# A change to a kernel

A Trainium2 kernel in raw Bass. Each change is traced through the code before it is run; then its result is given, and at the end why.

## The inputs

From the reference program:

~~~python
D_MODEL = 1024
BATCH = 1
SEQ = 256
DEPTH = 1
HEAD_DIM = 64
MIX_WIDTH = D_MODEL
ATT_HEADS = 8
GDN_HEADS = 8
ATT_WIDTH = ATT_HEADS * HEAD_DIM
GDN_WIDTH = GDN_HEADS * HEAD_DIM
MOBA_BLOCK = 256
MOBA_TOPK = 3
MOBA_QCHUNK = 32
GDN_CHUNK = 64
CONV_WIDTH = 4
D_FF = 4 * D_MODEL
REL_BUCKETS = 32
REL_MAX_EXACT = 16
REL_MAX_DIST = 128
EPS = 1e-6
IN_SIZES = [ATT_WIDTH, ATT_WIDTH, ATT_WIDTH, 3 * GDN_WIDTH, GDN_WIDTH, GDN_HEADS, GDN_HEADS]
IN_COLS = sum(IN_SIZES)
CONV_WIDTH_2 = D_MODEL
CONV_K = 3
RET_HEADS = 4
RET_QK_DIM = D_MODEL // RET_HEADS
RET_V_DIM = 2 * RET_QK_DIM
RET_QK = RET_HEADS * RET_QK_DIM
RET_V = RET_HEADS * RET_V_DIM
CHUNK = 128
ROPE_BASE = 10000.0
D_FF_2 = -(-8 * D_MODEL // (3 * 256)) * 256
IN_SIZES_2 = (CONV_WIDTH_2, CONV_WIDTH_2, CONV_WIDTH_2, RET_QK, RET_QK, RET_V, RET_V, D_MODEL, D_MODEL)
N_IN = sum(IN_SIZES_2)
_drawn_inputs = setup_inputs
def setup_inputs(seed=0):
    out = dict(first_inputs(seed))
    for name, value in second_inputs(seed + 1).items():
        if name != "x":
            out[name + "_2"] = value
    return out
def setup_inputs(seed=0):
    import zlib
    import numpy as np
    out = dict(_drawn_inputs(seed))
    spreads = {}
    factors = {'g_ret_2': 6.306, 'g_ffn_2': 3.732}
    for name, (base, spread) in spreads.items():
        noise = np.random.default_rng([zlib.crc32(name.encode()), seed]).standard_normal(out[name].shape)
        drawn = base * np.exp(spread * noise) if base else spread * noise
        out[name] = __import__('jax').numpy.asarray(drawn.astype(out[name].dtype))
    for name, factor in factors.items():
        out[name] = (out[name] * factor).astype(out[name].dtype)
    return out
~~~

## The kernel

This version passes the check below. Parts that the changes do not touch are left out, as marked.

~~~python
import math
from contextlib import ExitStack
import numpy as np
import concourse.bass as bass
from concourse import mybir
F32 = mybir.dt.float32
FR = mybir.dt.float32r
ALU = mybir.AluOpType
ACT = mybir.ActivationFunctionType
AXX = mybir.AxisListType.X
EPS = 1e-6
S = 256
# ... lines 13 to 23 left out
BASE = 8
# ... lines 25 to 30 left out
def table_gdn():
    i = np.arange(128)[:, None]
    j = np.arange(128)[None, :]
    same = i // BASE == j // BASE
    parts = [(i <= j).astype(np.float32), -(i < j).astype(np.float32), np.ones((128, 128), np.float32),
             (same & (i < j)).astype(np.float32), same.astype(np.float32), (i % BASE == j).astype(np.float32),
# ... lines 37 to 40 left out
    half[:, 192:256] = np.tile(same[0:64, 0:64], (2, 1))
# ... lines 42 to 105 left out
for _n, _w in (("pre_mix", 8), ("pre_mlp", 8), ("g_mix", 8), ("g_ffn", 8), ("conv1", 48), ("conv2", 24),
               ("g_ret", 16), ("A_log", 8), ("dt_bias", 8), ("dec_f", 4), ("dec_b", 4), ("gdn_w", 64)):
    SM[_n] = (_at, _w)
    _at += _w
NSM = _at
class Line:
    def __init__(self, sem):
        self.sem, self.at, self.strict = sem, {}, False
    def begin(self, e):
        self.e, self.n, self.met, self.arrivals = e, 0, {}, {}
    def tick(self, *names):
        self.n += 1
        for name in names:
            self.at[name] = self.n
        return 1
    def mark(self, name):
        self.at[name] = self.n
    def wait_ge(self, by, name):
        value = by.at[name] if self.strict else by.at.get(name, 1)
        if value and self.met.get(by, 0) < value:
            self.met[by] = value
            self.e.wait_ge(by.sem, value)
    def wait_dma(self, sem, value=16):
        if self.arrivals.get(sem, 0) < value:
            self.arrivals[sem] = value
            self.e.wait_ge(sem, value)
# ... lines 132 to 138 left out
def rep(a, m):
    return a.unsqueeze(1).broadcast_to([128, m, a.shape[1]])
def cols(c):
    return slice(c * 512, c * 512 + 512)
def heads(a):
    return a.rearrange("p (h n) -> p h n", n=64)
# ... lines 145 to 158 left out
def memory(nc, top):
    M = Memory()
    def sb(stack, name, shape, dt=F32):
        return stack.enter_context(nc.sbuf_tensor("t_" + name, shape, dt))
    M.banks = top.enter_context(nc.psum_tensor("banks", [128, 8, 512], F32))
    M.bank = [M.banks[:, i, :] for i in range(8)]
    M.raw = sb(top, "raw", [128, RR, U])
    M.wh = sb(top, "wh", [128, HR, U], FR)
    M.wl = sb(top, "wl", [128, HR, U], FR)
    M.hx = sb(top, "hx", [128, 8, 2, S], FR)
    M.hh, M.hl = M.hx[:, :, 0, :], M.hx[:, :, 1, :]
    M.x = sb(top, "x", [128, 2, D])
    M.xt = sb(top, "xt", [128, 2, D])
    M.ident = sb(top, "ident", [128, 128])
    M.small = sb(top, "small", [128, 256])
    st = M.st = sb(top, "st", [128, 128])
    M.half = sb(top, "half", [128, 128])
    hold = sb(top, "hold", [128, 2048])
    M.wbc = hold[:, 0:1024]
    M.rest = M.wbc.rearrange("p (i n) -> p i n", i=2)
    M.junk, M.junk2 = hold[:, 1024:1536], hold[:, 1536:2048]
    M.ms, M.mp, M.part, M.xpart = st[:, 0:2], st[:, 2:4], st[:, 4:8], st[:, 8:12]
    M.lg, M.sp = st[:, 16:24], st[:, 24:32]
    M.mv, M.rs = st[:, 40:44].rearrange("p (n w) -> p n w", w=2), st[:, 44:46]
    with ExitStack() as p1:
        cin = M.cin = sb(p1, "cin", [128, 12, S + 3])
        cout = M.cout = sb(p1, "cout", [128, 12, S])
        tm = M.tm = sb(p1, "tm", [128, 2, 1536])
        kb = M.kb = sb(p1, "kb", [128, 2, 512])
        M.dU = sb(p1, "dU", [128, 16, 128])
        M.AT = hold[:].rearrange("p (s n) -> p s n", n=128)
        tab = M.tab = sb(p1, "tab", [128, 10, 128])
        gs = M.gs = sb(p1, "gs", [128, 256])
        cin1 = cin[:].rearrange("p a b -> p (a b)")
        cout1 = cout[:].rearrange("p a s -> p (a s)")
        M.ng8 = kb[:, 0, 0:384]
        M.X = cin1[:, 0:1024].rearrange("p (s n) -> p s n", s=16)
        M.sq = cin1[:, 0:2048]
        M.zz = cin1[:, 2048:3072].rearrange("p (t n) -> p t n", t=2)
        M.nearby = M.xt[:].rearrange("p t (s n) -> p (t s) n", n=128)
        M.XT = M.xt[:, 0, :].rearrange("p (s n) -> p s n", n=64)
        fold = tab[:, 7:10, :].rearrange("p a n -> p (a n)")
        M.levels = [fold[:, 64 * l:64 * l + 64] for l in range(len(LEVELS))]
        M.same64, M.eye64 = fold[:, 192:256], fold[:, 256:320]
# ... lines 203 to 209 stand in the diff
        M.sa1, M.eb1, M.sn = gs[:, 0:16], gs[:, 16:32], gs[:, 32:48]
        M.ea, M.beta, M.graw, M.gcum = gs[:, 48:56], gs[:, 56:72], gs[:, 72:88], gs[:, 88:104]
        M.eg, M.kdx, M.rn, M.so = gs[:, 104:120], gs[:, 120:136], gs[:, 136:168], gs[:, 176:192]
        M.ab_ = M.ng8[:, 0:128].rearrange("p (s i) -> p s i", i=BASE)
        M.xc = M.ng8[:, 128:256].rearrange("p (s i) -> p s i", i=BASE)
        M.pr = M.ng8[:, 256:384].rearrange("p (s i) -> p s i", i=BASE)
        M.co = M.sq[:, 1024:2048]
        M.Ug = [heads(kb[:, g, :]) for g in range(2)]
        M.zt = cout1[:, 0:1024].rearrange("p (c n) -> p c n", c=2)
        M.vn, M.S1 = tm[:, 1, 0:512], tm[:, 1, 512:768]
        M.o_all = M.sq[:, 0:1024].rearrange("p (c n) -> p c n", c=2)
        M.qs, M.r1 = M.sq[:, 1024:1536], M.sq[:, 1536:2048]
        M.osq = kb[:].rearrange("p c n -> p (c n)")
        with ExitStack() as pa:
            M.qT = sb(pa, "qT", [128, 4, S])
            M.kTa = sb(pa, "kTa", [128, 4, S])
            M.va = sb(pa, "va", [128, 2, 512])
            M.P = sb(pa, "P", [128, 2, 384])
            M.PT = sb(pa, "PT", [128, 2, 384])
            M.T = sb(pa, "T", [128, 2, 384])
            M.oh, M.ng = M.PT[0:32, 0, :], M.PT[0:8, 1, :]
            M.rb, M.rrow = M.va[0:32, 0, 0:8], M.va[0:8, 1, 0:384]
            def four(own, other):
                return [own[:, 0, :], own[:, 1, :], other[:, 0:384], other[:, 384:768]]
            M.Ps, M.PTs, M.Ts = four(M.P, cin1[:, 1024:1792]), four(M.PT, cout1[:, 0:768]), four(M.T, M.xt[:, 1, :])
    with ExitStack() as p2:
        M.up = sb(p2, "up", [128, 2, 512])
        M.tail = sb(p2, "tail", [128, 2, 512])
        M.rl = sb(p2, "rl", [128, 2, 512])
        M.sqb = sb(p2, "sqb", [128, 2, 512])
        M.mh = sb(p2, "mh", [128, 6, S], FR)
        M.ml = sb(p2, "ml", [128, 6, S], FR)
    with ExitStack() as p3:
        M.ya = sb(p3, "ya", [128, 2, D])
        M.Dm = sb(p3, "Dm", [128, 4, 512])
        M.vv = sb(p3, "vv", [128, 2, 512])
        with ExitStack() as pc:
# ... lines 247 to 256 left out
        M.gt = sb(p3, "gt", [128, 4, S])
        M.rt = sb(p3, "rt", [128, 2, 512])
        M.ry = sb(p3, "ry", [128, 4, S])
        M.rh = sb(p3, "rh", [128, 4, S], FR)
        M.rlo = sb(p3, "rlo", [128, 4, S], FR)
        M.sg = sb(p3, "sg", [128, 2, 2, 512])
        M.gh = sb(p3, "gh", [128, 8, S], FR)
        M.gl_ = sb(p3, "gl_", [128, 8, S], FR)
        M.bn = sb(p3, "bn", [128, 2, 8])
    with ExitStack() as p4:
        M.gl = sb(p4, "gl", [128, 2, 512])
        M.gsum = sb(p4, "gsum", [128, 2, 512])
        M.usum = sb(p4, "usum", [128, 2, 512])
        M.gtail = sb(p4, "gtail", [128, 2, 512])
        M.utail = sb(p4, "utail", [128, 2, 512])
        M.fh = sb(p4, "fh", [128, 4, S], FR)
        M.fl = sb(p4, "fl", [128, 4, S], FR)
    return M
def build(nc, A, out):
    with ExitStack() as top:
        M = memory(nc, top)
        PE, AC, DV, PO = (Line(top.enter_context(nc.semaphore(n + "_done"))) for n in ("pe", "act", "dve", "pool"))
        raw_in = [top.enter_context(nc.semaphore(f"raw_in{i}")) for i in range(RR)]
        LD = {n: top.enter_context(nc.semaphore("in_" + n)) for n in (
            "x0", "x1", "small", "ident", "tab", "onehot", "neg", "rbT", "scr", "skew", "post_mix", "post_mlp",
            "dist", "rope", "g_final", *(f"T{h}" for h in range(8)))}
        s_out = top.enter_context(nc.semaphore("out_written"))
        at = {}
        H, W = (M.hh, M.hl), (M.wh, M.wl)
        bank, st, gs, tab, ident = M.bank, M.st, M.gs, M.tab, M.ident
        acc = [[0, 1], [2, 3]]
        TAPS = [("tap", a, 3) for a in range(8)]
        def par(name):
            a, w = SM[name]
            return M.small[:, a:a + w]
        def tensor(e):
# ... lines 293 to 304 left out
            def drain(b, by, name):
                free[b] = (by, name)
# ... lines 307 to 312 left out
            def transpose(o, i):
                q.wait_dma(LD["ident"])
                return e.transpose(o, i, ident[:])
            def b_unit(tile, arrived, by, name, kind="B", to=None, mid=None, halved=False):
# ... lines 317 to 328 left out
                for n_, (c, k, n) in enumerate(order):
                    if halved and n_ == 8 * nt:
                        q.wait_ge(DV, ("lo", i, 0))
                    elif halved and n_ == 12 * nt:
# ... lines 333 to 401 left out
            def a_pair(name, act, arrived, ks, outs, hooks={}, ahead=0):
# ... lines 403 to 410 left out
                for t, n_ in order:
# ... lines 412 to 424 left out
                    elif kk == 1 and n == 2 and c == 1:
# ... lines 426 to 455 left out
            def between(g, drains):
# ... lines 457 to 459 left out
                for t in range(2):
# ... lines 461 to 471 left out
                    for k in range(8):
                        q.wait_ge(DV, ("lo", i0 + k // 4))
                        for n, (a, w) in enumerate(((0, 0), (0, 1), (1, 0))):
# ... lines 475 to 480 left out
                            elif n == 2 and k == 7:
# ... lines 482 to 485 left out
            b = take("bias", 0)
            opened(b)
            q.wait_dma(LD["onehot"])
            q.wait_dma(LD["rbT"])
            e.matmul(bank[b][0:8, 0:384], M.rb, M.oh, start=True, stop=True).then_inc(q.sem, q.tick("bias"))
# ... lines 491 to 493 left out
            b_unit("ab", x_in, AC, "ab", "Z", to=1, halved=True)
            def gates():
                b = take("gates")
                opened(b)
                q.wait_ge(AC, "ab")
                transpose(bank[b][:, 0:128], M.ab[:, 0:128])
                transpose(bank[b][:, 128:256], M.ab[:, 128:256]).then_inc(q.sem, q.tick("gates"))
                drain(b, DV, "eb")
            def token_major(w):
                for c in range(2):
                    b = take(("tm", w, c), 2 * w + c if w < 2 else None)
                    opened(b)
                    for a in range(4):
                        q.wait_ge(AC, ("silu", 2 * w + a // 2))
                        m = transpose(bank[b][:, a * 128:a * 128 + 128], M.cout[:, 4 * w + a, c * 128:c * 128 + 128])
                    m.then_inc(q.sem, q.tick(("tm", w, c)))
                    drain(b, AC, ("sq" if w < 2 else "tm", w, c))
            def queries_and_keys():
                token_major(0)
                token_major(1)
            for u in range(6):
                b_unit(("conv", u), x_in, AC, ("cin", u), halved=u == 0,
                       mid=gates if u == 0 else queries_and_keys if u == 5 else None)
                if u == 1:
                    b = take("sums")
                    opened(b)
                    q.wait_dma(LD["tab"])
                    q.wait_ge(DV, "graw")
                    e.matmul(bank[b][:, 0:16], M.triu, M.graw, start=True, stop=True)
                    e.matmul(bank[b][:, 16:32], M.ones, M.graw, start=True, stop=True).then_inc(q.sem, q.tick("sums"))
                    drain(b, DV, "kdx0")
                elif u == 3:
                    for g in range(4):
                        b = take(("decay", g), g)
                        opened(b)
                        for i in range(4):
                            s = 4 * g + i
# ... lines 531 to 537 stand in the diff
                for w, (src, name) in enumerate(((M.tm[:, c, 512:1024], ("nk", c)), (M.kb[:, c, :], ("kb", c)),
                                                 (M.tm[:, c, 0:512], ("nq", c)))):
                    b = take(("kT", c, w))
                    opened(b)
                    q.wait_ge(DV, name)
                    for a in range(4):
                        m = transpose(bank[b][:, a * 128:a * 128 + 128], src[:, a * 128:a * 128 + 128])
                    m.then_inc(q.sem, q.tick(("kT", c, w)))
                    drain(b, AC, ("kT", c, w))
            b_unit(("qk", 1), x_in, AC, ("qk", 1))
            def att_scores(p):
                bs = [take(("S", 2 * p + w)) for w in range(2)]
                q.wait_ge(AC, ("qk", 3))
                for b in bs:
                    opened(b)
                for w, b in enumerate(bs):
                    r = slice(64 * w, 64 * w + 64)
                    e.matmul(bank[b][:, 0:128], M.qT[r, p, 0:128], M.kTa[r, p, 0:128], start=True, stop=True)
                for w, b in enumerate(bs):
                    r = slice(64 * w, 64 * w + 64)
                    e.matmul(bank[b][:, 128:384], M.qT[r, p, 128:256], M.kTa[r, p, :], start=True,
                             stop=True).then_inc(q.sem, q.tick(("S", 2 * p + w)))
                    drain(b, DV, ("P", 2 * p + w))
            def att_turn(p):
                for h in (2 * p, 2 * p + 1):
                    b = take(("Pt", h))
                    opened(b)
                    q.wait_ge(DV, ("Pn", h))
                    for i in range(3):
                        m = transpose(bank[b][:, i * 128:i * 128 + 128], M.Ps[h % 4][:, i * 128:i * 128 + 128])
                    m.then_inc(q.sem, q.tick(("Pt", h)))
                    drain(b, AC, ("PT", h))
            def att_out(p):
                b = take(("PV", p), 3)
                opened(b)
                q.wait_ge(AC, ("PT", 2 * p + 1))
                q.wait_ge(AC, ("va", 1))
# ... lines 575 to 602 left out
            for i in range(2):
                opened(i)
                e.matmul(bank[i][:], M.same, M.sq[:, i * 512:i * 512 + 512], start=True,
# ... lines 606 to 626 left out
            for l in range(len(LEVELS)):
                for g in range(2):
# ... lines 629 to 635 left out
                    drain(b, DV, ("Ug", l, g))
# ... lines 637 to 646 left out
                for g in range(2):
                    b = take(("R", l, g))
                    opened(b)
                    q.wait_ge(DV, ("Ug", l, g))
                    if l:
                        q.wait_ge(AC, ("XT", l, g))
                    for i in range(8):
                        u, x = lambda p: M.Ug[g][p, i, :], lambda p: M.XT[p, 8 * g + i, :]
# ... lines 655 to 694 left out
            def after_state():
# ... lines 696 to 708 left out
                for h in range(8):
                    m = e.matmul(bank[b][:, h * 64:h * 64 + 64], M.dU[:, h, :], M.vn[:, h * 64:h * 64 + 64],
# ... lines 711 to 739 left out
            def last_outputs():
# ... lines 741 to 743 left out
                for h in range(8):
                    m = e.matmul(bank[b][:, h * 64:h * 64 + 64], M.dU[:, 8 + h, :], M.vn[:, h * 64:h * 64 + 64],
# ... lines 746 to 783 left out
            for i in range(4):
                wide_unit(("xc", i), x_mix2, DV, ("gcv", i))
                wide_unit(("gc", i), x_mix2, DV, ("gcs0", i), pair=0)
# ... lines 787 to 939 left out
        def scalar(e):
# ... lines 941 to 966 left out
            def square_of(a, o, name):
                q.wait_ge(q, "junk")
                e.activation(M.junk, a, ACT.Square, scale=1.0 / 32, accum_out=o).then_inc(q.sem, q.tick(name, "junk"))
# ... lines 970 to 976 left out
            def scale_x(g, t):
                q.wait_ge(PO, ("rstd", g, t))
                e.activation(M.xt[:, t, cols(1)], M.x[:, t, cols(1)], ACT.Copy,
                             scale=M.ms[:, t:t + 1]).then_inc(q.sem, q.tick(("xn", g, t, 1)))
            def turn_x(g, w):
                for k in range(8):
                    b = at["turn", g, k // 2]
                    q.wait_dma(LD["small"])
                    q.wait_ge(PE, ("turn", g, k // 2))
                    e.activation(M.hh[:, k, :], bank[b][:, k % 2 * S:k % 2 * S + S], ACT.Copy,
                                 scale=w[:, k:k + 1]).then_inc(q.sem, q.tick(("xh", g, k)))
            def leading_of_x(g, t, k, w):
# ... lines 989 to 992 left out
                e.activation(M.hh[:, k, t * 128:t * 128 + 128], bank[at["turn", g, t, p]][:, c], ACT.Copy,
                             scale=w[:, k:k + 1]).then_inc(q.sem, q.tick(("xh", g, t, k)))
# ... lines 995 to 1019 left out
            e.dma_start(ident[:], A["ident"]).then_inc(LD["ident"], 16)
            e.dma_start(M.small[:, 0:NSM], A["small"]).then_inc(LD["small"], 16)
            for t in range(2):
                q.wait_dma(LD[f"x{t}"])
# ... lines 1024 to 1026 left out
            turn_x("in", par("pre_mix"))
# ... lines 1028 to 1031 left out
            cw = par("conv1").rearrange("p (a k) -> p a k", k=4)
# ... lines 1033 to 1039 left out
                    q.wait_ge(PE, ("tm", w, c))
                    e.copy(M.tm[:, c, w * 512:w * 512 + 512], bank[b][:]).then_inc(q.sem, q.tick(("tm", w, c)))
                    if w < 2:
                        for name in TAPS:
                            q.wait_ge(DV, name)
                        o = (c * 2 + w) * 512
                        e.activation(M.sq[:, o:o + 512], bank[b][:], ACT.Square).then_inc(
                            q.sem, q.tick(("sq", w, c)))
            for u in range(6):
                next_unit()
                if u == 5:
                    token_major(0)
                    token_major(1)
                elif u == 0:
                    q.wait_ge(DV, "sn0")
                    e.activation(M.sn, M.sn, ACT.Exp).then_inc(q.sem, q.tick("sn1"))
                    q.wait_ge(DV, "eb")
                    e.activation(M.eb1, M.eb1, ACT.Exp, scale=-1.0).then_inc(q.sem, q.tick("eb1"))
                    q.wait_dma(LD["small"])
                    e.activation(M.ea, par("A_log"), ACT.Exp).then_inc(q.sem, q.tick("ea"))
                    q.wait_ge(q, "sn1")
                    e.activation(M.sn, M.sn, ACT.Ln, bias=1.0).then_inc(q.sem, q.tick("sn2"))
                q.wait_ge(PE, ("conv", u))
                e.copy(M.cin[:, 2 * u:2 * u + 2, 3:], halves(bank[at["conv", u]][:])).then_inc(
                    q.sem, q.tick(("cin", u)))
                q.wait_ge(q, ("cin", u))
                q.wait_ge(PO, "pad")
                for i in range(2):
                    a = 2 * u + i
                    e.activation(M.cout[:, a, :], M.cin[:, a, 0:S], ACT.Copy,
                                 scale=cw[:, a, 0:1]).then_inc(q.sem, q.tick(("tap", a, 0)))
                if u == 1:
                    q.wait_ge(DV, "gc")
                    e.activation(M.eg, M.gcum, ACT.Exp).then_inc(q.sem, q.tick("eg"))
                    q.wait_ge(DV, "kdx0")
                    e.activation(M.kdx, M.kdx, ACT.Exp).then_inc(q.sem, q.tick("kdx"))
                elif u:
# ... lines 1077 to 1083 stand in the diff
                q.wait_ge(PE, ("qk", u))
                e.activation((M.qT, M.kTa)[u // 2][:, 2 * (u % 2):2 * (u % 2) + 2, :], halves(bank[at["qk", u]][:]),
                             ACT.Copy, scale=(0.125, 1.0)[u // 2]).then_inc(q.sem, q.tick(("qk", u)))
            next_unit()
            token_major(2)
            next_unit()
# ... lines 1090 to 1097 stand in the diff
                    q.wait_ge(PE, ("kT", c, w))
                    e.copy(dst, quarters(bank[at["kT", c, w]][:])).then_inc(q.sem, q.tick(("kT", c, w)))
            qk(1)
            qk(2)
            qk(3)
            def att_exp(h):
                nm, sm = (gs[:, 192 + 4 * (h % 4) + a:194 + 4 * (h % 4) + a] for a in (0, 2))
                q.wait_ge(DV, ("nm", h))
                for i, (lo, hi_) in enumerate(((0, 128), (128, 384))):
                    e.activation(M.Ps[h % 4][:, lo:hi_], M.Ps[h % 4][:, lo:hi_], ACT.Exp, bias=nm[:, i:i + 1],
                                 accum_out=sm[:, i:i + 1]).then_inc(q.sem, q.tick(("exp", h)))
            def att_turn(p):
                for h in (2 * p, 2 * p + 1):
                    q.wait_ge(PE, ("Pt", h))
                    if p >= 2:
                        q.wait_ge(PE, ("PV", p - 2))
                    e.copy(M.PTs[h % 4], bank[at["Pt", h]][:, 0:384]).then_inc(q.sem, q.tick(("PT", h)))
            def att_out(p):
                q.wait_ge(PE, ("PV", p))
                q.wait_ge(PE, "w_in read")
                e.copy(M.hh[:, p, :], bank[3][:, 0:256]).then_inc(q.sem, q.tick(("oh", p)))
            for i in range(2):
                q.wait_ge(PE, ("co", i))
                e.copy(M.co[:, i * 512:i * 512 + 512], bank[i][:]).then_inc(q.sem, q.tick(("co", i)))
            next_unit()
            att_exp(0)
            att_exp(1)
            for c in range(2):
                q.wait_ge(PE, ("va", c))
                e.copy(M.va[:, c, :], bank[at["va", c]][:]).then_inc(q.sem, q.tick(("va", c)))
                if c == 0:
                    next_unit()
            att_turn(0)
            for g in range(2):
                q.wait_ge(PE, ("Xt", g))
                e.copy(M.X[:, 8 * g:8 * g + 8, :], heads(bank[at["Xt", g]][:])).then_inc(q.sem, q.tick(("X", 0, g)))
                att_exp(2 + g)
            att_out(0)
            for l in range(len(LEVELS)):
                if l:
                    for g in range(2):
                        q.wait_ge(PE, ("Xi", l, g))
                        e.copy(M.XT[:, 8 * g:8 * g + 8, :], heads(bank[at["Xi", l, g]][:])).then_inc(
# ... lines 1141 to 1144 left out
                for g in range(2):
                    q.wait_ge(PE, ("R", l, g))
                    e.copy(dst[:, 8 * g:8 * g + 8, :], heads(bank[at["R", l, g]][:])).then_inc(
# ... lines 1148 to 1170 left out
            def gated_norm(c, name):
                q.wait_ge(DV, name)
                e.activation(M.osq[:, c * 512:c * 512 + 512], M.o_all[:, c, :], ACT.Square,
                             scale=0.125).then_inc(q.sem, q.tick(("osq", c)))
# ... lines 1175 to 1188 left out
            between("mlp", par("pre_mlp"), lambda t: ("up", t), M.up)
# ... lines 1190 to 1202 left out
            for i in range(2, 16):
# ... lines 1204 to 1210 left out
                if i == 9:
                    q.wait_ge(DV, "sp0")
                    e.activation(M.sp, M.sp, ACT.Exp).then_inc(q.sem, q.tick("sp1"))
                    q.wait_ge(q, "sp1")
                    e.activation(M.sp, M.sp, ACT.Ln, bias=1.0).then_inc(q.sem, q.tick("sp2"))
            next_unit()
            next_unit()
            between("mix2", par("g_mix"), lambda t: ("vv", 0, t), M.vv)
# ... lines 1219 to 1229 left out
            for i in range(4):
# ... lines 1231 to 1233 left out
                rest(("gc", i), ("gbs", i - 1) if i else None)
# ... lines 1235 to 1239 left out
                e.activation(M.Dm[:, i, :], M.Dm[:, i, :], ACT.Exp).then_inc(q.sem, q.tick(("D", i)))
# ... lines 1241 to 1314 left out
            w = par("g_ffn")
# ... lines 1316 to 1348 left out
            for t in range(2):
# ... lines 1350 to 1352 left out
                e.activation(M.xt[:, t, 0:384], M.xt[:, t, 0:384], ACT.Copy, scale=M.ms[:, t:t + 1]).then_inc(
                    q.sem, q.tick(("out", t)))
            assert done[0] == len(PLAN)
        def vector(e):
# ... lines 1357 to 1359 left out
            def lo(upto):
                while done[0] < min(upto + 1, len(PLAN)):
# ... lines 1362 to 1367 left out
                    e.tensor_tensor(M.wl[:, h, 0:n], M.raw[:, r, 0:n], M.wh[:, h, 0:n].bitcast(F32),
                                    ALU.subtract).then_inc(q.sem, q.tick(("lo", i)))
# ... lines 1370 to 1372 left out
            def lo_half(p, n=U):
# ... lines 1374 to 1378 left out
                e.tensor_tensor(M.wl[:, i % HR, a], M.raw[:, i % RR, a], M.wh[:, i % HR, a].bitcast(F32),
                                ALU.subtract).then_inc(q.sem, q.tick(("lo", i, p), *[("lo", i)] * p))
            def tt(o, a, b, op, *names):
                return e.tensor_tensor(o, a, b, op).then_inc(q.sem, q.tick(*names))
# ... lines 1383 to 1386 left out
            def stt(o, a, s, b, op0, op1, *names):
                return e.scalar_tensor_tensor(out=o, in0=a, scalar=s, in1=b, op0=op0,
                                              op1=op1).then_inc(q.sem, q.tick(*names))
            def norm_x(g, t):
                q.wait_ge(AC, ("xsq", g, t, 1))
                stt(M.ms[:, t:t + 1], M.xpart[:, 2 * t:2 * t + 1], EPS, M.xpart[:, 2 * t + 1:2 * t + 2], ALU.add,
# ... lines 1393 to 1396 left out
            def turn_x(g, w):
                for k in range(8):
                    b = at["turn", g, k // 2]
                    q.wait_dma(LD["small"])
                    q.wait_ge(AC, ("xh", g, k // 2 * 2 + 1))
                    stt(M.hl[:, k, :], bank[b][:, k % 2 * S:k % 2 * S + S], w[:, k:k + 1], M.hh[:, k, :].bitcast(F32),
                        ALU.mult, ALU.subtract, ("xl", g, k))
            def trailing_of_x(g, t, ks, w):
                for k in ks:
                    p, c = place(k)
                    q.wait_ge(AC, ("xh", g, t, k))
                    stt(M.hl[:, k, t * 128:t * 128 + 128], bank[at["turn", g, t, p]][:, c], w[:, k:k + 1],
                        M.hh[:, k, t * 128:t * 128 + 128].bitcast(F32), ALU.mult, ALU.subtract, ("xl", g, t, k))
# ... lines 1410 to 1419 left out
            def mean_square(g, t):
                q.wait_ge(AC, ("psq", g, t, 1))
                stt(M.mp[:, t:t + 1], M.part[:, 2 * t:2 * t + 1], EPS, M.part[:, 2 * t + 1:2 * t + 2],
                    ALU.add, ALU.add, ("mp", g, t))
            def post_half(g, t, c):
                q.wait_ge(PO, ("post", g, t))
                q.wait_ge(q, ("m", g, t, c))
                stt(M.x[:, t, cols(c)], M.xt[:, t, cols(c)], M.mp[:, t:t + 1], M.x[:, t, cols(c)], ALU.mult,
# ... lines 1428 to 1449 left out
            for t in range(2):
                q.wait_dma(LD[f"x{t}"])
# ... lines 1452 to 1461 left out
            turn_x("in", par("pre_mix"))
            lo_half(0)
            lo_half(1)
            q.wait_ge(PE, "bias")
            q.wait_dma(LD["neg"])
            tt(M.rrow, bank[at["bias"]][0:8, 0:384], M.ng, ALU.add, "row")
            next_unit()
            cw = par("conv1").rearrange("p (a k) -> p a k", k=4)
            rq, rk = (M.rn.rearrange("p (c w h) -> p c w h", c=2, w=2)[:, :, w, :] for w in range(2))
            q.wait_ge(PE, "gates")
            pv = halves(bank[at["gates"]][:, 0:256])
            tt(M.sa, pv[:, :, 112:120], rep(par("dt_bias"), 2), ALU.add, "sa")
            e.tensor_copy(M.eb, pv[:, :, 120:128]).then_inc(q.sem, q.tick("eb"))
            q.wait_ge(q, "sa")
            stt(M.sn, M.sa1, -1.0, M.sa1, ALU.mult, ALU.min, "sn0")
            for u in range(6):
                next_unit()
                if u == 0:
                    q.wait_ge(AC, "eb1")
                    ts(M.eb1, M.eb1, 1.0, None, ALU.add, None, "eb2")
                    q.wait_ge(q, "eb2")
                    e.reciprocal(M.beta, M.eb1).then_inc(q.sem, q.tick("beta"))
                    q.wait_ge(AC, "sn2")
                    stt(M.sn, M.sa1, 0.0, M.sn, ALU.max, ALU.add, "sn3")
                    q.wait_ge(q, "sn3")
                    q.wait_ge(AC, "ea")
                    stt(M.graw.rearrange("p (c h) -> p c h", c=2), M.sn.rearrange("p (c h) -> p c h", c=2), -1.0,
                        rep(M.ea, 2), ALU.mult, ALU.mult, "graw")
                elif u == 5:
                    for c in range(2):
                        for w in range(2):
                            q.wait_ge(AC, ("sq", w, c))
                    e.tensor_reduce(M.rn, heads(M.sq), AXX, ALU.add).then_inc(q.sem, q.tick("rn0"))
                    q.wait_ge(q, "rn0")
                    ts(rq, rq, EPS, 64.0, ALU.add, ALU.mult, "rn1")
                    ts(rk, rk, EPS, None, ALU.add, None, "rn1")
                for k in range(1, 4):
                    for i in range(2):
                        a = 2 * u + i
                        q.wait_ge(AC if k == 1 else q, ("tap", a, k - 1))
                        stt(M.cout[:, a, :], M.cin[:, a, k:k + S], cw[:, a, k:k + 1], M.cout[:, a, :], ALU.mult,
                            ALU.add, ("tap", a, k))
                if u == 1:
                    q.wait_ge(PE, "sums")
                    b = at["sums"]
# ... lines 1507 to 1520 stand in the diff
                q.wait_ge(AC, ("tm", 1, c))
                tt(heads(M.tm[:, c, 512:1024]), heads(M.tm[:, c, 512:1024]), bc(rk[:, c, :], 64), ALU.mult, ("nk", c))
                q.wait_ge(q, ("nk", c))
                tt(heads(M.kb[:, c, :]), heads(M.tm[:, c, 512:1024]), bc(M.beta[:, 8 * c:8 * c + 8], 64), ALU.mult,
                   ("kb", c))
            next_unit()
            for c in range(2):
# ... lines 1528 to 1533 stand in the diff
                nm = gs[:, 192 + 4 * (h % 4):194 + 4 * (h % 4)]
                parts = ((0, 128), (128, 384))
                P = M.Ps[h % 4]
                q.wait_ge(PE, ("S", h))
                if h >= 4:
                    q.wait_ge(PE, ("Pt", h - 4))
                q.wait_dma(LD[f"T{h}"], 32)
                tt(P, bank[at["S", h]][:, 0:384], M.Ts[h % 4], ALU.add, ("P", h))
                q.wait_ge(q, ("P", h))
                for i, (l, r) in enumerate(parts):
                    e.tensor_reduce(nm[:, i:i + 1], P[:, l:r], AXX, ALU.max).then_inc(q.sem, q.tick(("nm0", h)))
                q.wait_ge(q, ("nm0", h))
                ts(nm, nm, -1.0, None, ALU.mult, None, ("nm", h))
            def att_norm(h):
                sm = gs[:, 194 + 4 * (h % 4):196 + 4 * (h % 4)]
                q.wait_ge(AC, ("exp", h))
                e.reciprocal(sm, sm).then_inc(q.sem, q.tick(("sm", h)))
                q.wait_ge(q, ("sm", h))
                for i, (l, r) in enumerate(((0, 128), (128, 384))):
                    ts(M.Ps[h % 4][:, l:r], M.Ps[h % 4][:, l:r], sm[:, i:i + 1], None, ALU.mult, None, ("Pn", h))
            def att_out(p):
                q.wait_ge(AC, ("oh", p))
                tt(M.hl[:, p, :], bank[3][:, 0:256], M.hh[:, p, :].bitcast(F32), ALU.subtract, ("ol", p))
            for g in range(8):
                s0 = 8 * (g // 4) + 4 * (g % 4 // 2) + g % 2
                v = bank[at["KQ", g]][:].rearrange("p (i w n) -> p i w n", i=2, w=2)
                a_, du = M.AT[:, s0:s0 + 3:2, :], M.dU[:, s0:s0 + 3:2, :]
                q.wait_ge(PE, ("KQ", g))
                q.wait_ge(q, "dS")
                tt(a_, v[:, :, 0, :], a_, ALU.mult, ("AT", g))
                tt(du, v[:, :, 1, :], du, ALU.mult, ("dq", g))
            next_unit()
            q.wait_ge(q, ("AT", 7))
            tt(M.nearby, M.AT, rep(M.near, 16), ALU.mult, "near")
            q.wait_ge(q, "near")
            blocks = M.nearby.rearrange("p s (b i) -> p s b i", i=BASE)
            for n in (8, 4, 2):
# ... lines 1571 to 1574 left out
            tt(M.sq[:, 0:1024].rearrange("p (n j) -> p n j", j=BASE), bc(M.ng8[:, 0:128], BASE), rep(M.delta, 128),
               ALU.mult, "spread")
            next_unit()
            tt(M.AT, M.AT, rep(ident[:], 16), ALU.add, "A")
# ... lines 1579 to 1585 left out
            e.tensor_copy(M.xc, rep(M.delta, 16)).then_inc(q.sem, q.tick(("xc0", 0)))
# ... lines 1587 to 1602 left out
            for l in range(len(LEVELS)):
                for g in range(2):
                    q.wait_ge(PE, ("U", l, g))
                    tt(M.Ug[g], heads(bank[at["U", l, g]][:]), rep(M.levels[l], 8), ALU.mult, ("Ug", l, g))
# ... lines 1607 to 1624 left out
            for which, dst in enumerate((M.r1, M.qs)):
                for w in range(2):
                    q.wait_ge(PE, ("onto", which, w))
                    tt(heads(dst).rearrange("p (j w) n -> p j w n", w=2)[:, :, w, :],
                       heads(bank[at["onto", which, w]][:, 0:256]), bc(eg1[:, :, w], 64), ALU.mult, ("onto", which, w))
                if which == 0:
                    q.wait_ge(q, ("onto", 0, 1))
                    q.wait_ge(PO, ("vb", 1))
                    tt(M.r1, M.tm[:, 1, 1024:1536], M.r1, ALU.subtract, "r1")
            next_unit()
            def gated_norm(c):
                o, so = M.o_all[:, c, :], M.so[:, c * 8:c * 8 + 8]
                q.wait_ge(AC, ("osq", c))
                e.tensor_reduce(so, heads(M.osq[:, c * 512:c * 512 + 512]), AXX, ALU.add).then_inc(
# ... lines 1639 to 1646 left out
                tt(heads(o), heads(o), bc(so, 64), ALU.mult, ("on", c))
                q.wait_ge(q, ("on", c))
                q.wait_ge(PO, ("zw", 1))
                tt(o, o, M.zz[:, c, :], ALU.mult, ("y", c))
            def turn_y(c):
                ts_ = slice(c * 128, c * 128 + 128)
                q.wait_ge(AC, ("yh", c))
                tt(M.hl[:, 4:8, ts_], quarters(bank[at["ty", c]][:]), M.hh[:, 4:8, ts_].bitcast(F32), ALU.subtract,
# ... lines 1655 to 1666 left out
            between("mlp", par("pre_mlp"), LD["post_mix"])
            q.mark("mlp")
            def square(i):
# ... lines 1670 to 1680 left out
                stt(M.sqb[:, q_, :], M.rl[:, q_, :], 0.0, M.rl[:, q_, :], ALU.max, ALU.mult, ("sqb", i))
# ... lines 1682 to 1685 left out
                tt(M.ml[:, 2 * r:2 * r + 2, :].rearrange("p a s -> p (a s)"), M.sqb[:, q_, :],
                   M.mh[:, 2 * r:2 * r + 2, :].rearrange("p a s -> p (a s)").bitcast(F32), ALU.subtract, ("ml", i))
            dec = M.small[:, SM["dec_f"][0]:SM["dec_f"][0] + 8]
            for i in range(2, 16):
# ... lines 1690 to 1696 left out
                if i == 8:
                    ts(M.lg, dec, -1.0, None, ALU.mult, None, "lg0")
                    q.wait_ge(q, "lg0")
                    stt(M.sp, M.lg, -1.0, M.lg, ALU.mult, ALU.min, "sp0")
                elif i == 10:
                    q.wait_ge(AC, "sp2")
                    stt(M.sp, M.lg, 0.0, M.sp, ALU.max, ALU.add, "sp3")
# ... lines 1704 to 1707 left out
            between("mix2", par("g_mix"), LD["post_mlp"])
# ... lines 1709 to 1711 left out
            cw2 = par("conv2").rearrange("p (a k) -> p a k", k=3)
# ... lines 1713 to 1718 left out
            for i in range(4):
# ... lines 1720 to 1724 left out
                whole(v, ("gc", i), ("gcs0", i))
# ... lines 1726 to 1728 left out
                for k in range(3):
                    for a in range(2):
# ... lines 1731 to 1736 left out
                        else:
                            q.wait_ge(q, ("cv", i, a, k - 1))
                            stt(M.cv[:, s, a, :], M.uc[:, s, a, k:k + S], w[:, k:k + 1], M.cv[:, s, a, :], ALU.mult,
# ... lines 1740 to 1747 left out
                tt(M.yl[:, 2 * i:2 * i + 2, :], M.cv[:, s], M.yh[:, 2 * i:2 * i + 2, :].bitcast(F32), ALU.subtract,
                   ("cyl", i))
                q.wait_ge(q, "lg")
                q.wait_dma(LD["dist"])
                ts(M.Dm[:, i, :], M.dist[:, 0, :], M.lg[:, i:i + 1], None, ALU.mult, None, ("D0", i))
                q.wait_ge(q, ("D0", i))
                stt(M.Dm[:, i, :], M.dist[:, 1, :], M.lg[:, 4 + i:5 + i], M.Dm[:, i, :], ALU.mult, ALU.add, ("D1", i))
            def rotate(h, w):
# ... lines 1756 to 1759 left out
                q.wait_dma(LD["rope"])
# ... lines 1761 to 1764 left out
                tt(halves(M.ra[:, w, 0, :]), v, rep(M.rope[:, 0, :], 2), ALU.mult, ("ra", h, w))
                tt(halves(M.ra[:, w, 1, :]), v, rep(M.rope[:, 1, :], 2), ALU.mult, ("rb", h, w), ("turned", h, w))
            def scores(h):
                q.wait_ge(PE, ("sc", h))
                q.wait_ge(AC, ("D", h))
                stt(M.Dm[:, h, :], bank[at["sc", h]][:], 1.0 / 16, M.Dm[:, h, :], ALU.mult, ALU.mult, ("DP", h))
# ... lines 1771 to 1789 left out
            for h in range(4):
# ... lines 1791 to 1806 left out
                for n in range(2):
# ... lines 1808 to 1810 left out
                    ts(M.rt[:, n, :], bank[at["rv", h, n]][:], M.mv[:, n, 0:1], M.rs[:, n:n + 1], ALU.subtract,
# ... lines 1812 to 1823 left out
                for u in range(2):
# ... lines 1825 to 1831 left out
                    tt(M.rlo[:, 2 * u:2 * u + 2, :], M.ry[:, 2 * u:2 * u + 2, :],
                       M.rh[:, 2 * u:2 * u + 2, :].bitcast(F32), ALU.subtract, ("rlo", h, u))
# ... lines 1834 to 1844 left out
            def turn_merged(cb):
                for p in (2 * cb, 2 * cb + 1):
                    q.wait_ge(AC, ("mgh", p))
                    tt(M.gl_[:, 2 * p:2 * p + 2, :], halves(bank[at["mt", p]][:]),
                       M.gh[:, 2 * p:2 * p + 2, :].bitcast(F32), ALU.subtract, ("mgl", p))
# ... lines 1850 to 1868 left out
            w = par("g_ffn")
# ... lines 1870 to 1881 left out
            for i in range(11):
# ... lines 1883 to 1895 left out
                tt(M.fl[:, 2 * s:2 * s + 2, :].rearrange("p a s -> p (a s)"), M.gl[:, s, :],
                   M.fh[:, 2 * s:2 * s + 2, :].rearrange("p a s -> p (a s)").bitcast(F32), ALU.subtract, ("fl", i))
# ... lines 1898 to 1901 left out
            for t in range(2):
                for c in range(2):
# ... lines 1904 to 1906 left out
                    q.wait_dma(LD["g_final"])
# ... lines 1908 to 1914 left out
        def gpsimd(e):
            q = PO
            q.begin(e)
            def tt(o, a, b, op, *names):
                return e.tensor_tensor(o, a, b, op).then_inc(q.sem, q.tick(*names))
            def root(a, name):
                q.wait_ge(q, "half")
                tt(a, a, M.half[:, 0:a.shape[1]], ALU.pow, name)
            def rstd(g, t):
                q.wait_ge(DV, ("ms", g, t))
                root(M.ms[:, t:t + 1], ("rstd", g, t))
            def load_T(h):
                skew, dst = A["skew"], M.Ts[h % 4]
                q.wait_dma(LD["skew"])
                if h >= 4:
                    q.wait_ge(DV, ("P", h - 4))
                e.dma_start(dst[:, 128:384], bass.AP(skew.tensor, h * 128 * 384 + 127,
                                                     [[383, 128], [1, 256]])).then_inc(LD[f"T{h}"], 16)
                e.dma_start(dst[:, 0:128], bass.AP(skew.tensor, h * 128 * 384 + 255,
                                                   [[383, 128], [1, 128]])).then_inc(LD[f"T{h}"], 16)
            e.memset(M.half[:], -0.5).then_inc(q.sem, q.tick("half"))
            e.memset(M.cin[:, :, 0:3], 0.0).then_inc(q.sem, q.tick("pad"))
            e.dma_start(M.oh, A["onehot"]).then_inc(LD["onehot"], 16)
            e.dma_start(M.ng, A["neg"]).then_inc(LD["neg"], 16)
            e.dma_start(M.rb, A["rbT"]).then_inc(LD["rbT"], 16)
            rstd("in", 0)
            rstd("in", 1)
            e.dma_start(tab[:], A["tab"].rearrange("p (a n) -> p a n", n=128)).then_inc(LD["tab"], 16)
            q.wait_ge(DV, "row")
            e.dma_start(A["scr"], M.rrow).then_inc(LD["scr"], 16)
            q.wait_dma(LD["scr"])
            e.dma_start(A["skew"], bass.AP(A["scr"].tensor, 0, [[384, 8], [0, 128], [1, 384]])).then_inc(LD["skew"], 16)
            load_T(0)
            load_T(1)
            q.wait_ge(DV, "rn1")
            root(M.rn, "rn")
            for c in range(2):
                o = heads(M.tm[:, c, 1024:1536])
# ... lines 1953 to 1969 stand in the diff
            for c in range(2):
                q.wait_ge(DV, ("so1", c))
                root(M.so[:, c * 8:c * 8 + 8], ("so", c))
            def between(g):
                for t in range(2):
                    q.wait_ge(DV, ("mp", g, t))
                    root(M.mp[:, t:t + 1], ("post", g, t))
                    rstd(g, t)
            between("mlp")
            q.wait_ge(DV, "mlp")
            e.dma_start(M.wbc, A["post_mlp"].partition_broadcast(128)).then_inc(LD["post_mlp"], 16)
            between("mix2")
            for by in (PE, AC, DV):
                q.wait_ge(by, "mix2")
            e.dma_start(M.dist, A["dist"].rearrange("p (a n) -> p a n", a=2)).then_inc(LD["dist"], 16)
            e.dma_start(M.rope[:], A["rope"].rearrange("p (a n) -> p a n", a=2)).then_inc(LD["rope"], 16)
            e.memset(M.uc[:], 0.0).then_inc(q.sem, q.tick("uc"))
            for h in range(4):
                for w, dst in enumerate((M.qr, M.kr)):
                    va, vb = halves(M.ra[:, w, 0, :]), halves(M.ra[:, w, 1, :])
                    q.wait_ge(DV, ("rb", h, w))
                    tt(dst[:, 2 * h, :], va[:, 0], vb[:, 1], ALU.subtract, ("rot0", h, w))
                    tt(dst[:, 2 * h + 1, :], va[:, 1], vb[:, 0], ALU.add, ("rot", h, w))
            q.mark("conv done")
            for by in (PE, AC, DV):
                q.wait_ge(by, "conv done")
            gw = par("g_ret")
            for h in range(4):
                for a in range(4):
                    q.wait_ge(AC, ("gts", h, a // 2))
                    e.tensor_scalar(M.gt[:, a, :], M.gt[:, a, :], gw[:, 4 * h + a:4 * h + a + 1], None,
                                    ALU.mult).then_inc(q.sem, q.tick(("gt", h, a)))
                q.wait_ge(DV, ("rs", h))
                root(M.rs, ("rs", h))
            for t in range(2):
                rstd("ffn", t)
            q.mark("ffn")
            for by in (PE, AC, DV):
                q.wait_ge(by, "ffn")
            e.dma_start(M.wbc, A["g_final"].partition_broadcast(128)).then_inc(LD["g_final"], 16)
            for t in range(2):
                rstd("out", t)
        def sync(e):
# ... lines 2013 to 2021 left out
            for t in range(2):
                e.dma_start(M.x[:, t, :], A["x"][t * 128:t * 128 + 128, :]).then_inc(LD[f"x{t}"], 16)
# ... lines 2024 to 2041 left out
def kernel(**inputs):
# ... lines 2043 to 2046 left out
    for i, u in enumerate(PLAN):
# ... lines 2048 to 2050 left out
        elif u[0] == "Z":
            W[i, :, 0:1024] = w[:, u[2]:u[2] + 128].reshape(8, 128, 128).transpose(1, 0, 2).reshape(128, 1024)
            W[i, :, 1024:] = 0
        elif u[0] == "C":
# ... lines 2055 to 2057 left out
    small = np.empty((128, NSM), np.float32)
    def put(name, a):
        small[:, SM[name][0]:SM[name][0] + SM[name][1]] = a
# ... lines 2061 to 2065 left out
    for name, key in (("A_log", "A_log"), ("dt_bias", "dt_bias"), ("dec_f", "dec_f_2"), ("dec_b", "dec_b_2"),
                      ("gdn_w", "gdn_norm_w")):
        put(name, np.broadcast_to(g[key][0], (128, SM[name][1])))
    onehot, neg = table_onehot()
    arrays = {
        "W": W, "x": np.ascontiguousarray(g["x"][0]), "small": small, "ident": np.eye(128, dtype=np.float32),
        "tab": table_gdn(), "onehot": onehot, "neg": neg, "rbT": np.ascontiguousarray(g["rel_bias"].T),
# ... lines 2073 to 2085 left out
~~~

## The check

Each version is built for the chip and then run in the instruction-level simulator with its race detector on. The run must end, and the outputs must be finite and agree with the reference within bounds. A version can fail by a data race, a semaphore race, a deadlock, NaN or inf, wrong values, a read of memory that it has not written, or a refusal by the build. The simulator fills memory that was never written with NaN and refuses most reads of bytes that still belong to an earlier tile.

## Change 1, to the kernel above

~~~diff
--- before.py
+++ after.py
@@ -203,7 +203,7 @@
         M.kT = cout1[:, 0:1024].rearrange("p (j s) -> p j s", j=4)
         M.kq = cout1[:, 1024:3072].rearrange("p (j c w n) -> p j c w n", j=4, c=2, w=2)
         M.kd = tm[:, 0, 0:512]
-        M.triu, M.nstrict, M.ones, M.near, M.same, delta, M.cap = (tab[:, i, :] for i in range(7))
+        M.triu, M.nstrict, M.ones, M.near, M.same, delta, _ = (tab[:, i, :] for i in range(7))
         M.delta = delta[:, 0:BASE]
         M.ab = M.dU[:, 0:2, :].rearrange("p a n -> p (a n)")
         M.sa, M.eb = (gs[:, i:i + 16].rearrange("p (c h) -> p c h", c=2) for i in (0, 16))
@@ -531,7 +531,7 @@
                             m = e.matmul(bank[b][:, i * 128:i * 128 + 128],
                                          M.graw[:, s:s + 1].broadcast_to([128, 128]), M.triu, start=True, stop=True)
                         m.then_inc(q.sem, q.tick(("decay", g)))
-                        drain(b, DV, ("dU", g))
+                        drain(b, AC, ("drop", g))
             c_block("z", x_in, [(AC, ("zz", t)) for t in range(2)], lambda: token_major(2))
             b_unit(("qk", 0), x_in, AC, ("qk", 0))
             for c in range(2):
@@ -1077,7 +1077,16 @@
                     if u == 2:
                         silu_of(0)
                     silu_of(u - 1)
-                    if u == 5:
+                    if u == 3:
+                        q.wait_ge(DV, "gc")
+                        for g in range(4):
+                            b = at["decay", g]
+                            q.wait_ge(PE, ("decay", g))
+                            for i in range(4):
+                                s = 4 * g + i
+                                e.activation(M.dU[:, s, :], bank[b][:, i * 128:i * 128 + 128], ACT.Relu, scale=-1.0,
+                                             bias=M.gcum[:, s:s + 1]).then_inc(q.sem, q.tick(("drop", g)))
+                    elif u == 5:
                         silu_of(5)
             def qk(u):
                 next_unit()
@@ -1090,8 +1099,7 @@
             for c in range(2):
                 q.wait_ge(PE, ("z", c))
                 e.activation(M.zz[:, c, :], bank[at["z", c]][:], ACT.Silu).then_inc(q.sem, q.tick(("zz", c)))
-            q.wait_ge(DV, ("dU", 3))
-            e.activation(M.dU[:], M.dU[:], ACT.Exp).then_inc(q.sem, q.tick("dexp"))
+            e.activation(M.dU[:], M.dU[:], ACT.Exp, scale=-1.0).then_inc(q.sem, q.tick("dexp"))
             qk(0)
             for c in range(2):
                 for w, dst in enumerate((M.kT[:, :, c * 128:c * 128 + 128], M.kq[:, :, c, 0, :], M.kq[:, :, c, 1, :])):
@@ -1507,14 +1515,6 @@
                     e.tensor_copy(M.gcum, bank[b][:, 0:16]).then_inc(q.sem, q.tick("gc"))
                     q.wait_ge(q, "gc")
                     tt(M.kdx, bank[b][:, 16:32], M.gcum, ALU.subtract, "kdx0")
-                elif u == 3:
-                    for g in range(4):
-                        b = at["decay", g]
-                        q.wait_ge(PE, ("decay", g))
-                        for i in range(4):
-                            s = 4 * g + i
-                            stt(M.dU[:, s, :], bank[b][:, i * 128:i * 128 + 128], M.gcum[:, s:s + 1], M.cap,
-                                ALU.subtract, ALU.min, ("dU", g))
             next_unit()
             q.wait_ge(PO, "rn")
             for c in range(2):
@@ -1528,6 +1528,8 @@
                 tt(heads(M.tm[:, c, 0:512]), heads(M.tm[:, c, 0:512]), bc(rq[:, c, :], 64), ALU.mult, ("nq", c))
             q.wait_ge(AC, "dexp")
             tt(M.AT, M.dU[:], rep(M.nstrict, 16), ALU.mult, "dS")
+            q.wait_ge(q, "dS")
+            tt(M.dU[:], M.dU[:], rep(M.triu, 16), ALU.mult, "dU")
             next_unit()
             next_unit()
             def att_scores(h):
@@ -1953,17 +1955,18 @@
                 q.wait_ge(AC, ("tm", 2, c))
                 q.wait_ge(DV, "beta")
                 tt(o, o, bc(M.beta[:, 8 * c:8 * c + 8], 64), ALU.mult, ("vb", c))
-            for c in range(2):
-                z = heads(M.zz[:, c, :])
-                q.wait_ge(AC, ("zz", c))
-                q.wait_dma(LD["small"])
-                tt(z, z, rep(par("gdn_w"), 8), ALU.mult, ("zw", c))
             q.wait_ge(AC, ("kT", 1, 2))
             q.wait_ge(AC, "kdx")
             tt(heads(M.kd), heads(M.tm[:, 0, 512:1024]), bc(M.kdx[:, 0:8], 64), ALU.mult, "kd")
             q.wait_ge(DV, "ab_")
             for h in range(2, 8):
                 load_T(h)
+            q.wait_ge(DV, ("Ug", 2, 1))
+            for c in range(2):
+                z = heads(M.zz[:, c, :])
+                q.wait_ge(AC, ("zz", c))
+                q.wait_dma(LD["small"])
+                tt(z, z, rep(par("gdn_w"), 8), ALU.mult, ("zw", c))
             for by in (PE, AC, DV):
                 q.wait_ge(by, "attention")
             e.dma_start(M.wbc, A["post_mix"].partition_broadcast(128)).then_inc(LD["post_mix"], 16)
~~~

### Trace

1. Hunks in order.
   - The name `M.cap` for `tab` slot 6 is dropped.
   - The PE decay banks (`take(("decay", g), g)`) are now drained by AC `("drop", g)`.
   - AC at u == 3 writes `M.dU` with 16 Relu activations from four banks.
   - AC loses the wait on DV `("dU", 3)`, and its Exp takes scale -1.
   - DV loses the 16 subtract/min operations.
   - DV gains `M.dU *= triu` after `dS`.
   - Pool moves the `zz` product behind `kd`, the `load_T` calls and a wait on DV `("Ug", 2, 1)`.

2. Values. The decay matmul uses `graw` column s, broadcast, against `triu` (i <= j), so each row i holds G[j], the running sum. The old form was G[j]-G[i], capped. The new Relu gives max(G[i]-G[j], 0), and the Exp gives exp(-that). `graw` is -softplus times exp(A_log), so it is negative and G falls.
   - For i = 3, j = 10, the difference is positive, and the result is exp(G[10]-G[3]), as before.
   - At i = j it is 1.
   - For i = 10, j = 3, the Relu gives 0 and the Exp gives 1, which is not a wanted coefficient.
   
   Does that 1 escape? `M.AT` takes `nstrict`, which is zero there. `M.dU` takes `triu`, zero there and one on the diagonal. The Exp never exceeds 1, so nothing overflows. The printed consumers of the decay come after both masks.

3. Names and table. `_` takes slot 6 and the unpacking still has seven targets. The printed uses of `M.cap` are gone; unseen lines cannot be judged. `rep(M.triu, 16)` is [128,16,128], matching `M.dU`. `triu` arrives with `LD["tab"]`: PE waits for it before `"sums"`, and DV waits on PE `"sums"`.

4. AC block inputs. The bias `M.gcum[:, s:s+1]` is written by DV as `"gc"`, and AC waits for that. Each bank g is read after PE `("decay", g)`. For g = 0, s = 0..3; for g = 3, s = 12..15. A [P,1] fp32 bias and a PSUM source are legal for ScalarE, since it reads PSUM and computes func(scale*in+bias). The tick `("drop", g)` ends at the fourth activation, and the next opener of that bank waits on that tick. No DV instruction reads these banks now, so no second reader can collide.

5. Can that block hang? At u = 3 AC first waits for PE `("conv", 3)`, writes `cin` and tap 0, runs the silu calls, and then waits for decay. PE issues decay right after `b_unit(("conv", 3))`, needing `graw` and the earlier drains of banks 0..3. Those drains (`row`, `ab`) both precede AC's block. DV's `gc` comes at u = 1. PE's `token_major`, blocked on `("drop", g)`, is released by AC, which waits for nothing from it there. No cycle appears.

6. `M.ab` aliases `M.dU[:, 0:2]`. Has PE finished its `gates` transposes when AC overwrites slots 0 and 1? AC waited at u = 0 on DV `"eb"`, and DV issued that after waiting on PE `"gates"`. Ordered. AC's own earlier write of `ab` was waited for by PE before those transposes.

7. AC Exp now reads what AC itself wrote, and the removed wait was on DV. ScalarE issue order alone is no guarantee; the Trainium skill's VectorE page reports stale same-engine reads for a ScalarE accumulator output also. Is there a later self-wait? At u = 4, `q.wait_ge(q, ("cin", 4))` has a tick above all sixteen `drop` ticks, and u = 5 does the same. The in-place Exp is covered.

8. What else rode on the removed waits? AC after the Exp writes `qT`/`kTa` and, after PE `("kT", c, w)`, `kT` over `cout1`; these have their own waits. On DV, the decay wait guarded reads of the banks and the write of `M.dU`, both moved to AC. DV's later access to `M.dU` waits for `"dexp"`.

9. DV: `dS` reads `M.dU`, then `q.wait_ge(q, "dS")` precedes the in-place product ticked `"dU"`, so write after read is ordered. The KQ loop then does `tt(du, v..., du, ...)`, having waited on PE `("KQ", g)` and on `"dS"`, one tick too low. No printed line waits on `"dU"`. Is the read after write open? The VectorE page says DRAIN does not make it safe, so another chain must exist.

10. Count the units. `ab` is unit 0 and conv is 1..6. `z`, a `c_block`, is two units, 7 and 8; qk 0 is 9 and qk 1 is 10. DV before `"dU"` has one `next_unit`, six in the loop and one after it, plus the half-split units. Both `ab` and `conv 0` are consumed halved, so at most units 0 and 1 come from halves, and eight more end at unit 9. The two `next_unit()` calls after `"dU"` then produce `lo` for 10 and 11 (for 9 and 10 with a lead one smaller). The body of `next_unit` is left out, and one unit per call is inferred.

11. PE runs `b_unit(("qk", 1))`, unit 10, before the attention helpers and the hidden KQ matmuls. It needs the trailing words of unit 10, whose DV tick is above `"dU"`. DV ticks complete in order, so KQ 0 comes after the completion of the `"dU"` product. DV's wait on PE `("KQ", 0)` therefore carries it back. For g = 0 the slots are 0 and 2; for g = 7 they are 13 and 15; all are under this chain. The missing named wait closes transitively, subject to the KQ issue being in lines 575 to 602.

12. PE reads of `M.dU` in the output matmuls come after the KQ products, whose reads are past the mask. Their waits are in lines left out.

13. Pool. Does `("Ug", 2, 1)` exist? `levels` takes 64 columns each and `same64` begins at 192, so three levels, l = 0..2, fit. Does DV reach it without `zw`? Printed `zw` is awaited only in `gated_norm`, far later. `kd` and `load_T(2..7)` are issued before the new wait, so attention and state are not starved. `("vb", 1)` is earlier still.

14. `zz` occupies `cin1` 2048:3072. `X` ends at 1024, `sq` at 2048, and the extra `Ps` at 1792, so delaying the product exposes it to no printed overwrite. `kd` keeps its own waits on `("kT", 1, 2)` and `"kdx"`, which cover the PE reads of `tm[:, 0, 0:512]`. Nothing there depended on `zw`.

15. Weighing. The algebra, the banks and the Pool move close. The riskiest new access is the DV read of `M.dU` in the KQ loop after the mask product; `q.wait_ge(PE, ("KQ", g))` closes it, through PE's need for unit 10. The remaining doubt is a data race if the hidden lead of `next_unit` differs. The forecast is a pass.

Verdict before the run: it passes the check (chance of passing: 75 in 100).

### Result

The version failed with a data race.

~~~text
RaceCondition: Single-core race (core 0)
READ(t_dU) without proper synchronization with prior op WRITE(t_dU) which is DVE instruction #84, but this READ is only synchronized with DVE instructions through #83.
Prior Instruction I-1718 : DVE TensorTensor wait:S[dve_done]>=83 out=[dt.float32@t_dU_set:[[2048, 128], [1, 2048]]] in=[dt.float32@t_dU_set:[[2048, 128], [1, 2048]], dt.float32@t_tab_set:[[1280, 128], [0, 16], [1, 128]]] op=AluOpType.mult  update:S[dve_done]++1
Current Instruction I-1727 : DVE TensorTensor out=[dt.float32@t_dU_set:[[2048, 128], [256, 2], [1, 128]]] in=[dt.float32@banks_set+2176:[[4096, 128], [256, 2], [1, 128]], dt.float32@t_dU_set:[[2048, 128], [256, 2], [1, 128]]] op=AluOpType.mult  update:S[dve_done]++1
~~~

## Trying a fix

Step 9 found this pair. DVE #84, I-1718, is the mask product ticked `"dU"`; I-1727 is `tt(du, ...)` in the KQ loop, synchronized only through #83, the tick of `"dS"`. The PE wait does not cover #84. The loop must wait for `"dU"`, which also covers `"dS"`.

~~~diff
--- before.py
+++ after.py
@@ -1562,5 +1562,5 @@
                 a_, du = M.AT[:, s0:s0 + 3:2, :], M.dU[:, s0:s0 + 3:2, :]
                 q.wait_ge(PE, ("KQ", g))
-                q.wait_ge(q, "dS")
+                q.wait_ge(q, "dU")
                 tt(a_, v[:, :, 0, :], a_, ALU.mult, ("AT", g))
                 tt(du, v[:, :, 1, :], du, ALU.mult, ("dq", g))
~~~

The wait becomes 84, so both the read and the write of `M.dU` in the loop follow the mask product, and `M.AT` stays ordered since 83 is lower. The awaited tick belongs to an earlier DVE instruction, so no cycle arises, and no tick or memory total changes. The remaining risk is a hidden second race around the delayed `zz` product or in the left-out readers of `M.dU`; the printed waits make it small. Chance of passing: 88 in 100.

The patched version passed the check.

The pass confirms that a wait reaching `"dU"` orders the KQ loop's read of `M.dU` after the mask product; the patched version was not run on a chip. The patch cures the fault: the loop now names the write that it reads. It keeps all of change 1 and gives up no part of it. The printed lines show no other place to mend. The moved `zz` product ran only together with the rest.

## Why change 1 failed

The deciding rule is the message's: a read must be synchronized with the tick of the last write to its bytes, and a wait on an earlier tick of the same engine does not reach it. Before change 1 the wait on `dS` was enough, because DV's and AC's writes of `M.dU` all preceded `dS`.

On a chip this is likely harmless (not run). The VectorE page reports stale reads between consecutive operations and says that one intervening DVE operation removes them. The `("AT", 0)` product stands between, and slots 0 and 2 are not the tail. That is a measurement, not a guarantee.

The trace in hindsight. Step 9 found the exact hole: "one tick too low. No printed line waits on `"dU"`." Steps 10 and 11 talked it away through the unit pipeline.

Step 10 miscounts. It gives "one `next_unit`, six in the loop and one after it". The printed DV code has two after the loop: one before `q.wait_ge(PO, "rn")` and one before the `("nq", c)` loop. That makes nine calls. By the step's own premises (units 0 and 1 from halves, one unit per call), they supply units 2 to 10. Unit 10 is therefore ready before the mask product, and PE's `("qk", 1)` carries no tick from it.

The body of `next_unit` is left out, so the chain was also an inference and could not close the step. The KQ matmuls are not printed. The printed transposes `("kT", c, w)`, which fill `M.kT` and `M.kq` through AC, wait on DV only for `("nk", c)`, `("kb", c)` and `("nq", c)`, all ticked before `dS`. Step 11's "The missing named wait closes transitively" is false. So is step 15's statement that `q.wait_ge(PE, ("KQ", g))` closes the access "through PE's need for unit 10", on which the forecast of a pass rests.

To carry over. When a write by ScalarE, VectorE or GpSimd is added after the tick that a later reader or writer of the same bytes waits for, require a wait that reaches the new tick or, on the same engine, an explicit drain in between. If a chain through another engine is to replace it, recount every link, and do not rest it on a helper whose body is not printed.
